# A change to a kernel

A Trainium2 kernel in Tile. Each change is traced through the code before it is run; then its result is given, and at the end why.

## The inputs

From the reference program:

~~~python
D_MODEL = 2048
BATCH = 1
SEQ = 512
DEPTH = 2
N_META = 16
GRID_W = 64
EPS = 1e-5
N_EVEN = (DEPTH + 1) // 2
N_ODD = DEPTH // 2
SSD_HEAD_DIM = 64
SSD_WIDTH = D_MODEL
SSD_HEADS = SSD_WIDTH // SSD_HEAD_DIM
SSD_GROUPS = 8
SSD_STATE = 128
SSD_GN = SSD_GROUPS * SSD_STATE
SSD_CONV = 5
SSD_CONV_CH = SSD_WIDTH + 2 * SSD_GN
CHUNK = 128
CONV_WIDTH = D_MODEL
CONV_KERNEL = 31
IN_E_SIZES = (SSD_WIDTH,
              SSD_WIDTH,
              SSD_GN,
              SSD_GN,
              SSD_HEADS,
              SSD_HEADS,
              CONV_WIDTH,
              CONV_WIDTH,
              CONV_WIDTH)
IN_E = sum(IN_E_SIZES)
OUT_E = SSD_WIDTH + CONV_WIDTH
NA_HEAD_DIM = 64
NA_WIDTH = D_MODEL
NA_HEADS = NA_WIDTH // NA_HEAD_DIM
NA_KH = 8
NA_KW = 16
IN_O = 4 * NA_WIDTH
kernel_name = "hybrid_ssd_conformer_natten_encoder"
_drawn_inputs = setup_inputs
def setup_inputs(seed: int = 0) -> dict:
    key = jax.random.key(seed)
    ks = jax.random.split(key, 24)
    f32 = jnp.float32
    ne, no = N_EVEN, N_ODD
    def nrm(k, shape, scale):
        return jax.random.normal(k, shape, f32) * scale
    dt0 = jnp.exp(jax.random.uniform(ks[6], (ne, 2, SSD_HEADS), f32, math.log(1e-3), math.log(1e-1)))
    return {
        "x": nrm(ks[0], (BATCH, SEQ, D_MODEL), 1.0),
        "meta_tokens": nrm(ks[1], (N_META, D_MODEL), 1.0),
        "e_norm_g": 1.0 + nrm(ks[2], (ne, D_MODEL), 0.02),
        "e_w_in": nrm(ks[3], (ne, D_MODEL, IN_E), D_MODEL ** -0.5),
        "e_conv_w": nrm(ks[4], (ne, SSD_CONV, SSD_CONV_CH), SSD_CONV ** -0.5),
        "e_conv_b": nrm(ks[5], (ne, SSD_CONV_CH), 0.02),
        "e_dt_bias": dt0 + jnp.log(-jnp.expm1(-dt0)),
        "e_A_log": jnp.log(jax.random.uniform(ks[7], (ne, 2, SSD_HEADS), f32, 1.0, 16.0)),
        "e_D": 1.0 + nrm(ks[8], (ne, SSD_HEADS), 0.1),
        "e_ssd_norm_g": 1.0 + nrm(ks[9], (ne, SSD_WIDTH), 0.02),
        "e_dw_w": nrm(ks[10], (ne, CONV_KERNEL, CONV_WIDTH), CONV_KERNEL ** -0.5),
        "e_dw_b": nrm(ks[11], (ne, CONV_WIDTH), 0.02),
        "e_ln_g": 1.0 + nrm(ks[12], (ne, CONV_WIDTH), 0.02),
        "e_ln_b": nrm(ks[13], (ne, CONV_WIDTH), 0.02),
        "e_w_out": nrm(ks[14], (ne, OUT_E, D_MODEL), OUT_E ** -0.5),
        "o_norm_g": 1.0 + nrm(ks[15], (no, D_MODEL), 0.02),
        "o_w_in": nrm(ks[16], (no, D_MODEL, IN_O), D_MODEL ** -0.5),
        "o_rpb": nrm(ks[17], (no, NA_HEADS, 2 * NA_KH - 1, 2 * NA_KW - 1), 0.1),
        "o_w_out": nrm(ks[18], (no, NA_WIDTH, D_MODEL), NA_WIDTH ** -0.5),
        "final_norm_g": 1.0 + nrm(ks[19], (D_MODEL,), 0.02),
    }
def setup_inputs(seed=0):
    import zlib
    import numpy as np
    out = dict(_drawn_inputs(seed))
    spreads = {}
    factors = {'e_norm_g': 3.063,
     'e_conv_b': 2.984,
     'e_ssd_norm_g': 4.989,
     'e_dw_b': 7.484,
     'e_ln_g': 8.0,
     'e_ln_b': 8.0,
     'o_norm_g': 8.0,
     'o_rpb': 8.0,
     'final_norm_g': 24.731,
     'e_D': 27.845}
    for name, (base, spread) in spreads.items():
        noise = np.random.default_rng([zlib.crc32(name.encode()), seed]).standard_normal(out[name].shape)
        drawn = base * np.exp(spread * noise) if base else spread * noise
        out[name] = __import__('jax').numpy.asarray(drawn.astype(out[name].dtype))
    for name, factor in factors.items():
        out[name] = (out[name] * factor).astype(out[name].dtype)
    return out
~~~

## The kernel

This version passes the check below. Parts that the changes do not touch are left out, as marked.

~~~python
from collections import deque
from contextlib import ExitStack
import numpy as np
import concourse.bacc as bacc
import concourse.bass as bass
import concourse.tile as tile
from concourse import mybir
from concourse._compat import with_exitstack
from concourse.bass_utils import run_bass_kernel_spmd
F32 = mybir.dt.float32
F32R = mybir.dt.float32r
AF = mybir.ActivationFunctionType
ALU = mybir.AluOpType
P = 128
D = 2048
KT = D // P
# ... lines 17 to 19 left out
S = 512
L = NM + S
HL = L // 2
GW = 64
GR = S // GW
# ... lines 25 to 58 left out
NORMF = 2
# ... lines 60 to 75 left out
def hybrid_encoder(ctx: ExitStack, tc: tile.TileContext, hT, win, wdt, wout, oin, oout, par, con,
# ... lines 77 to 79 left out
    cp = ctx.enter_context(tc.tile_pool(name="cp", bufs=1))
    ring = ctx.enter_context(tc.tile_pool(name="ring", bufs=16))
    wp = ctx.enter_context(tc.tile_pool(name="wp", bufs=3))
    tp = ctx.enter_context(tc.tile_pool(name="tp", bufs=2))
    dr = ctx.enter_context(tc.tile_pool(name="dr", bufs=1, space=bass.MemoryType.DRAM))
    pstack = ctx.enter_context(ExitStack())
    psp = [pstack.enter_context(tc.tile_pool(name="pp", bufs=2, space=bass.MemoryType.PSUM))]
    cst = cp.tile([P, NCON], F32, name="cst")
    prm = cp.tile([P, NPAR], F32, name="prm")
    nc.scalar.dma_start(prm[:, :KT], par[:, :KT])
    nc.scalar.dma_start(cst[:, CON["one"][0]:], con[:, CON["one"][0]:])
    def pool(**kw):
        return tc.tile_pool(reuse_waits="tile", **kw)
    def pr(n, a=0, b=None):
        lo, hi = PAR[n]
        return prm[:, lo + a:(hi if b is None else lo + b)]
    def cn(n):
        lo, hi = CON[n]
        return cst[:, lo:hi]
    ident = cn("id")
    ones = cn("one")
    def h2(ap):
        return ap.rearrange("p (a b) -> p a b", a=2)
    def tok(ap):
        return h2(ap)[:, :, NB:]
    yz_d = dr.tile([KT, P, L], F32, name="yz_d")
    cv_d = dr.tile([KT, P, L], F32, name="cv_d")
    pt_d = dr.tile([KT, P, L], F32, name="pt_d")
    yb_d = dr.tile([KT, P, L], F32, name="yb_d")
    t4_d = dr.tile([KH, P, HL], F32, name="t4_d")
    h1_d = dr.tile([KT, P, L], F32, name="h1_d")
    o_d = dr.tile([KT, P, S], F32, name="o_d")
    vqk_d = dr.tile([3 * KT, P, L], F32, name="vqk_d")
    panels = [wdt]
    glu = lambda i: [win[80 + i], win[64 + i]]
    gcut = [0, 1, 2, 3, 4, 6, 7, 8, 10]
    for g in range(NG):
        for i in range(gcut[g], gcut[g + 1]):
            panels += glu(i)
        panels += [win[32 + g], win[40 + g], win[16 + 2 * g], win[17 + 2 * g], win[2 * g], win[2 * g + 1]]
    for i in range(gcut[NG], KT):
        panels += glu(i)
    panels += [win[48 + m] for m in range(KT)]
    vqk = [(0, 0), (2, 0)] + [(1, p) for p in range(KT)] + [(k, p) for p in range(1, KT) for k in (0, 2)]
    base = (32, 0, 16)
    for seq in ([wout[0, (m + 2 * NORM) % KT] for m in range(KT)], [wout[1, m] for m in range(KT)], [oin[base[k] + p] for k, p in vqk]):
# ... lines 126 to 132 stand in the diff
    pend = deque()
    AHEAD = 3
    wx = [None, None]
    def load(a, hf, pool=None, tag="raw", bufs=3):
        raw = (pool or wp).tile([P, KH, a.shape[2]], F32, name=tag, tag=tag, bufs=bufs)
        nc.sync.dma_start(raw, a[:, hf * KH:(hf + 1) * KH, :])
        return raw
    class Entry:
        def __init__(self, get, issue=None, post=None):
            self.get, self.issue, self.post, self.issued = get, issue, post, False
        def early(self):
            if self.issue and not self.issued:
                self.issued = True
                self.issue()
    def block_ops(pa, pb, last=False):
        s = {}
        def start():
            s["y"] = load(pb, 0, wx[0], "wy", 2)
            nc.gpsimd.dma_start(s["y"], pb[:, KH:, :], accum_op=ALU.add)
        def keep(n, *a):
            s[n] = load(*a)
            return s[n]
        def sum2(o, a, b, op):
            return lambda: nc.vector.tensor_tensor(s[o], s[a], s[b], op=op)
        def second():
            s["d"] = load(pb, 1)
            return s["y"]
        def both():
            keep("a", pa, 0)
            return keep("b", pa, 1, wx[0], "wb", 1)
        def two():
            s["z"] = wx[0].tile([P, KH, P], F32, name="wy", tag="wy", bufs=2)
            sum2("z", "y", "a", ALU.add)()
            sum2("b", "b", "z", ALU.add)()
        def left():
            s["z"] = wx[0].tile([P, KH, P], F32, name="wy", tag="wy", bufs=2)
            sum2("z", "y", "a", ALU.add)()
        def third():
            s["d"] = load(pb, 1)
            return s["z"]
        def fourth():
            s["d"] = load(pb, 1)
            return s["a"]
        if last == 3:
            return [Entry(lambda: keep("a", pa, 0), start, sum2("a", "y", "a", ALU.add)),
                    Entry(lambda: keep("b", pa, 1, wx[0], "wb", 1), None, sum2("b", "b", "a", ALU.add)),
                    Entry(lambda: s["b"]),
                    Entry(fourth, None, sum2("a", "a", "d", ALU.subtract)),
                    Entry(lambda: s["a"]),
                    Entry(lambda: s["y"]),
                    Entry(lambda: s["d"])]
        if last == 2:
            return [Entry(lambda: keep("a", pa, 0), start, left),
                    Entry(lambda: keep("b", pa, 1, wx[0], "wb", 1), None, sum2("b", "b", "z", ALU.add)),
                    Entry(third, None, sum2("z", "z", "d", ALU.subtract)),
                    Entry(lambda: s["z"]),
                    Entry(lambda: s["d"]),
                    Entry(lambda: s["y"]),
                    Entry(lambda: s["b"])]
        if last:
            return [Entry(lambda: keep("d", pb, 1), start),
                    Entry(both, None, two),
                    Entry(lambda: s["b"], None, sum2("d", "z", "d", ALU.subtract)),
                    Entry(lambda: s["a"]),
                    Entry(lambda: s["d"]),
                    Entry(lambda: s["y"]),
                    Entry(lambda: s["z"])]
        return [Entry(lambda: s["y"], start),
                Entry(lambda: keep("a", pa, 0), None, sum2("y", "y", "a", ALU.add)),
                Entry(lambda: keep("b", pa, 1, wx[0], "wb", 1), None, sum2("b", "b", "y", ALU.add)),
                Entry(second, None, sum2("y", "y", "d", ALU.subtract)),
                Entry(lambda: s["y"]),
                Entry(lambda: s["b"]),
                Entry(lambda: s["d"])]
# ... lines 207 to 212 stand in the diff
        e = todo.popleft()
        e.early()
        pend.append((e.get(), e.post))
        for e in list(todo)[:EARLY]:
            if wx[0] is not None:
                e.early()
    def fetch():
        if todo and not pend:
            take()
        raw, post = pend.popleft()
        M = raw.shape[2]
        wh = wp.tile([P, KH, M], F32R, name="wh", tag="wh")
        wl = wp.tile([P, KH, M], F32R, name="wl", tag="wl")
        nc.scalar.activation(wh, raw, AF.Copy)
        def low():
            nc.vector.tensor_tensor(wl, raw, wh.bitcast(F32), op=ALU.subtract)
            halves.append((wh, wl, M))
            if post:
                post()
            if todo:
                take()
        return low
    def sproj(bt, evac, n=HL, order=ORD, bank=BANK, hook=None, mid=None, o=0):
        while len(halves) < AHEAD and (todo or pend):
            fetch()()
        banks = {}
        for i, b in enumerate(order):
            wh, wl, M = halves.popleft()
            new = bank[b] not in banks
            if new:
                banks[bank[b]] = wx[1].tile([P, 512], F32, name="pb", tag="pb")[:, :n]
            hs, ls, lo = bt[b]
            acc = banks[bank[b]]
            for k in range(KH):
                for j, (w, u) in enumerate(((wh, hs[k]), (wh, ls[k]), (wl, hs[k]))):
                    nc.tensor.matmul(acc, w[:, k, :], u[:, lo + o:lo + o + n], start=(new and k == 0 and j == 0),
                                     stop=(k == KH - 1 and j == 2), skip_group_check=not new)
                if mid and k == KH // 2:
                    mid(b)
            evac(b, acc, banks)
            if pend:
                fetch()()
            if hook:
                hook(i)
    def proj(hs, ls, lo=0, N=HL):
        nb = 1 if N > HL else 2
        while len(halves) < AHEAD and (todo or pend):
            fetch()()
        ps = None
        for hf in range(2):
            wh, wl, M = halves.popleft()
            if ps is None:
                ps = psp[0].tile([P, nb, 512], F32, name="ps", tag="ps")
            for k in range(KH):
                kk = hf * KH + k
# ... lines 268 to 271 left out
            if pend:
                fetch()()
# ... lines 274 to 288 left out
        ps = pool.tile([P, 2, 512], F32, name="cs", tag=tag)
# ... lines 290 to 293 left out
    def rstd_row(acc, n, cw, pool, tag, dst=None, nb=2, mid=None):
        m = n // cw
        ps = pool.tile([P, nb, 512], F32, name="cs", tag=tag)
        acc = acc if isinstance(acc, list) else [acc]
# ... lines 298 to 314 left out
        if dst is not None:
            for i, t in enumerate(rows):
                nc.vector.tensor_copy(h2(dst)[:, i * nb:(i + 1) * nb], t)
# ... lines 318 to 320 left out
    spare = [cp.tile([P, L + NM], F32, name=n) for n in ("accl", "accy")]
    accl, accy = (t[:, :L] for t in spare)
# ... lines 323 to 332 left out
    with ExitStack() as c0:
        psb = c0.enter_context(tc.tile_pool(name="psb", bufs=1, space=bass.MemoryType.PSUM))
        sp = c0.enter_context(tc.tile_pool(name="sp", bufs=1))
# ... lines 336 to 341 left out
        wd0 = load(wdt, 0)
        nc.sync.dma_start(first_x[:, 0], hT[0])
        wd1 = load(wdt, 1)
        todo.popleft()
        todo.popleft()
        todo.extendleft([Entry(lambda: wd1), Entry(lambda: wd0)])
        fetch()()
        for tag, n, bufs in (("T", 2, 2), ("T", 2, 2), ("cq", 2, 2), ("cq", 2, 2), ("xb", 4, 1), ("pv", 4, 1)):
            t = first_x if not raws else sp.tile([P, n, L], F32, name="hraw", tag=tag, bufs=bufs)
            for i in range(n):
# ... lines 352 to 354 left out
                raws.append(t[:, i])
                if k in (5, 10):
                    fetch()()
        nc.gpsimd.dma_start(cst[:, :CON["one"][0]], con[:, :CON["one"][0]])
        nc.gpsimd.dma_start(prm[:, KT:], par[:, KT:])
        for k in range(KT):
            h, l = split(raws[k], pr("eg", k, k + 1))
            us.append(h)
            ls.append(l)
        rs0h = h2(rs0)
        def squares(lo, hi):
            for k in range(lo, hi):
                ac, raw = (accy, accl)[k % 2], raws[k]
# ... lines 368 to 378 left out
        def conv5(ps, ct, tag, bufs):
            x = xp[xpi[0] % 2]
            xpi[0] += 1
            nc.vector.tensor_tensor(h2(x[:, 2:L + 2]), ps, rs0h, op=ALU.mult)
# ... lines 383 to 412 left out
        def first_glu():
# ... lines 414 to 418 left out
            nc.vector.tensor_tensor(h2(u[:, 15:L + 15]), pv0, h2(sg0), op=ALU.mult)
            bgc.append(conv31(0, u))
        sg0 = gp.tile([P, L], F32, name="sg", tag="sig", bufs=1)
        v0 = sp.tile([P, L], F32, name="v0", tag="xs", bufs=4)
        ps = proj(us, ls)
        nc.scalar.activation(h2(v0)[:J], ps, AF.Copy)
        squares(0, 8)
        ps = proj(us, ls)
        nc.scalar.activation(h2(sg0), ps, AF.Copy)
        squares(8, KT)
        pp0 = []
        rstd_row([accl, accy], L, CH, psb, "big", rs0, mid=lambda: pp0.append(proj(us, ls)))
# ... lines 431 to 435 left out
        first_b.append(conv5(pb0, 16, "bT", 1))
# ... lines 437 to 482 left out
        for nm, src in (("fcol", fc), ("dcol", dt), ("wcol", wd)):
# ... lines 484 to 488 left out
            cols.append(t)
        fcol, dcol, wcol = cols
        def ssd(g, bT, cT, xs, zs):
# ... lines 492 to 498 left out
            for mk in ("mu", "ml"):
# ... lines 500 to 503 left out
                cbs.append(cb)
# ... lines 505 to 532 left out
            for i in range(2):
                gs, cs = [], []
                for j in range(2):
# ... lines 536 to 539 left out
                    for d in range(2):
# ... lines 541 to 548 left out
                        nc.scalar.activation(h2(cq[:, d]), pf[:, :, :HL], AF.Exp)
# ... lines 550 to 561 left out
                    gs.append(T)
                    cs.append(cq)
                py = psb.tile([P, 2, 512], F32, name="py", tag="big")
                for c in range(NC):
                    sl = slice(c * CH, (c + 1) * CH)
                    terms = [[], []]
                    for j in range(2):
                        hs = slice((2 * i + j) * HD, (2 * i + j + 1) * HD)
                        terms[j].append((xb[:, c, hs], gs[j][:, 0, sl]))
                        if c > 0:
                            terms[j].append((pv[:, c - 1, 0, hs], cs[j][:, 0, sl]))
                        if c < NC - 1:
                            terms[j].append((pv[:, NC - 2 - c, 1, hs], cs[j][:, 1, sl]))
# ... lines 575 to 582 left out
                nc.vector.scalar_tensor_tensor(h2(y), h2(y), pr("dd", ti, ti + 1), py[:, :, :HL], op0=ALU.mult, op1=ALU.add)
                nc.vector.tensor_tensor(y, y, zs[i], op=ALU.mult)
                nc.gpsimd.dma_start(yz_d[ti], y)
                if ti == 0:
                    nc.scalar.activation(accy, y, AF.Square)
                else:
                    nc.scalar.activation(zs[i], y, AF.Square)
                    nc.vector.tensor_tensor(accy, accy, zs[i], op=ALU.add)
# ... lines 591 to 594 left out
        def glu_tile(i):
            ps = proj(us, ls)
            sg = gp.tile([P, L], F32, name="sg", tag="sig", bufs=1)
            nc.vector.tensor_tensor(h2(sg), ps, rs0h, op=ALU.mult)
# ... lines 599 to 604 left out
            nc.vector.tensor_tensor(h2(u[:, 15:L + 15]), ps, h2(sg), op=ALU.mult)
            bgc.append(conv31(i, u))
            step()
        for g in range(NG):
# ... lines 609 to 616 left out
            for i in range(2):
                xs.append(conv5(proj(us, ls), 2 * g + i, "xs", 4))
                step()
            for i in range(2):
                ps = proj(us, ls)
                zt = sp.tile([P, L], F32, name="zt", tag="zt", bufs=2)
                nc.vector.tensor_tensor(h2(zt), ps, rs0h, op=ALU.mult)
                nc.scalar.activation(zt, zt, AF.Silu)
                zs.append(zt)
                step()
            bgs.append(ssd(g, bT, cT, xs, zs))
# ... lines 628 to 633 left out
    def slot(name="srt"):
# ... lines 635 to 643 left out
    with ExitStack() as c1:
# ... lines 645 to 652 left out
        def ln():
            nc.vector.tensor_scalar_mul(h2(mu), colsum([accl], psb, "cs"), 1.0 / D)
            yield 600
            for i in range(KT):
# ... lines 657 to 659 left out
                xc.append(t)
                sq = tp.tile([P, L], F32, name="sq", tag="st", bufs=2)
                if i == 0:
                    nc.scalar.activation(acq, t, AF.Square)
                else:
                    nc.scalar.activation(sq, t, AF.Square)
                    nc.vector.tensor_tensor(acq, acq, sq, op=ALU.add)
# ... lines 667 to 678 left out
        for m in range(KT):
            ps = proj(us, ls)
            t = zb.tile([P, L], F32, name="zb", tag="zb")
            nc.vector.tensor_tensor(h2(t), ps, rs0h, op=ALU.mult)
            nc.scalar.activation(t, t, AF.Silu)
            zbs.append(t)
            if bgc:
                pump(bgc, 7000)
                if not bgc:
                    bgs.append(ln())
# ... lines 689 to 695 left out
    def load_pair(p, tk, tq, vT, bts, q):
        def two(ap, o, step, n):
            return bass.AP(tensor=ap.tensor, offset=ap.offset + o, ap=[list(ap.ap[0]), [step, 2], [1, n]])
# ... lines 699 to 704 left out
        q.dma_start(h2(tq), tok(vqk_d[3 * p + 1]))
# ... lines 706 to 709 left out
    with ExitStack() as c1:
        sr.append(c1.enter_context(pool(name="sr2", bufs=SRC)))
# ... lines 712 to 715 left out
        def fill(src, g, q=nc.gpsimd):
            hs, ls = [], []
            for k in range(KT):
                t = src(k) if k in near else ready.pop(k) if k in ready else stream(src(k), q)
                h, l = split(t, None if g is None else pr(g, k, k + 1))
                hs.append(h)
                ls.append(l)
# ... lines 723 to 730 left out
        def combos(src, g=None):
            ta, tb = [], []
            add = nc.vector.tensor_tensor
            for k in range(KH):
# ... lines 735 to 747 left out
                ta.append(a)
                tb.append(b)
                yield
            yield ta, tb
        def fourth(hs, ls):
            ts = deque()
            for k in range(0, KH + 4, 2):
                now = [ts.popleft() for _ in range(2 if k >= 4 else 0)]
                for kk in range(k, min(k + 2, KH)):
                    t = slot("sr4")
                    nc.gpsimd.dma_start(t[:, :HL], t4_d[kk])
                    ts.append((hs[kk][:, HL:], ls[kk][:, HL:], t[:, :HL]))
# ... lines 760 to 767 left out
        def merge(x, y, o):
            u = ev.tile([P, HL], F32, name="u2", tag="u2", bufs=2)[:, o:]
            x1, x2, y1, y2 = x[:, o:HL], x[:, HL + o:], y[:, o:HL], y[:, HL + o:]
            vv, st = nc.vector.tensor_tensor, nc.vector.scalar_tensor_tensor
            def evac(n, p, banks):
                if n == 1:
                    nc.scalar.activation(x1, p, AF.Copy)
                elif n == 2:
                    vv(x1, x1, p, op=ALU.add)
                elif n == 6:
                    nc.scalar.activation(u, p, AF.Copy)
                    vv(y2, u, banks["c"], op=ALU.add)
                elif n == 7:
                    st(y2, y2, -1.0, p, op0=ALU.mult, op1=ALU.subtract)
                elif n == 3:
                    vv(x2, u, p, op=ALU.add)
                elif n == 4:
                    st(y1, u, -1.0, p, op0=ALU.mult, op1=ALU.subtract)
            return evac
        def merge_first(x, y, o):
            u = ev.tile([P, HL], F32, name="u2", tag="u2", bufs=2)[:, o:]
            x1, x2, y1, y2 = x[:, o:HL], x[:, HL + o:], y[:, o:HL], y[:, HL + o:]
            vv, st = nc.vector.tensor_tensor, nc.vector.scalar_tensor_tensor
            def evac(n, p, banks):
                if n == 1:
                    nc.scalar.activation(x1, p, AF.Copy)
                elif n == 2:
                    vv(x1, x1, p, op=ALU.add)
                elif n == 6:
                    nc.scalar.activation(u, p, AF.Copy)
                    vv(x2, u, banks["c"], op=ALU.add)
                elif n == 7:
                    st(y2, u, -1.0, p, op0=ALU.mult, op1=ALU.subtract)
                elif n == 5:
                    vv(x2, x2, p, op=ALU.add)
                    vv(y2, y2, p, op=ALU.subtract)
                elif n == 4:
                    st(y1, u, -1.0, p, op0=ALU.mult, op1=ALU.subtract)
            return evac
        def merge_last(x, y):
            x1, x2, y1, y2 = x[:, :HL], x[:, HL:], y[:, :HL], y[:, HL:]
            vv, cp = nc.vector.tensor_tensor, nc.scalar.activation
            def evac(n, p, banks):
                if n == 4:
                    cp(y1, p, AF.Copy, scale=-1.0)
                elif n == 2:
                    cp(x1, p, AF.Copy)
                elif n == 3:
                    cp(x2, p, AF.Copy)
                elif n == 1:
                    vv(x1, x1, p, op=ALU.add)
                elif n == 7:
                    cp(y2, p, AF.Copy, scale=-1.0)
                    vv(y1, y1, p, op=ALU.subtract)
                elif n == 5:
                    vv(x2, x2, p, op=ALU.add)
                    vv(y2, y2, p, op=ALU.subtract)
                elif n == 6:
                    vv(x2, x2, p, op=ALU.add)
                    vv(y1, y1, p, op=ALU.subtract)
                    vv(y2, y2, p, op=ALU.subtract)
# ... lines 829 to 831 left out
        def following(src, g):
            def go(hs, ls):
                filling.append(fill(src, g))
                return filling[0]
            return go
        def phase(src, g, done, n2=KT // 2, after=None, pre=lambda m: None, skip=lambda m: 0):
# ... lines 838 to 849 left out
            for j in range(NORM, n2):
# ... lines 851 to 856 left out
                elif j < n2 - 1:
# ... lines 858 to 869 left out
        def done_a(m, t, ps):
            if m == 0:
                rstd_row(accy, L, CH, wx[1], "pb", rsa, 1)
            if t is None:
                t = ev.tile([P, L], F32, name="cx", tag="xy", bufs=3)
                nc.scalar.activation(h2(t), ps, AF.Copy)
            nc.vector.tensor_tensor(t, t, rsa, op=ALU.mult)
            k = (m + 2 * NORM) % KT
            if m >= 2 * NORM:
                r = res.pop(m)
# ... lines 880 to 882 left out
        acc1 = accy
# ... lines 884 to 891 left out
        def done_b(m, t, ps):
            r0, r1 = res.pop(m)
            if r1 is not None:
                nc.vector.tensor_tensor(r0, r0, r1, op=ALU.add)
            if t is None:
                nc.vector.tensor_tensor(h2(r0), h2(r0), ps, op=ALU.add)
# ... lines 898 to 901 left out
            nc.scalar.activation(h2(r1)[:, :, :NB], h2(r0[:, :NM]), AF.Copy)
            for i in range(2):
                nc.scalar.activation(tok(r1)[:, i].rearrange("p (c r) -> p r c", r=GR),
# ... lines 905 to 910 left out
            else:
                sq = tp.tile([P, L], F32, name="sq1", tag="st", bufs=2)
                nc.scalar.activation(sq, r1, AF.Square)
                nc.vector.tensor_tensor(acc1, acc1, sq, op=ALU.add)
        phase(lambda k: yb_d[k], None, done_b, after=following(lambda k: near.get(k, h1_d[k]), "og"), pre=pre_b)
        rs1, rsq = rs0, rsa
        def done_c(m, t, ps):
            if m == 0:
                rstd_row(acc1, L, CH, wx[1], "pb", rs1, 1)
                nc.vector.tensor_scalar_mul(rsq, rs1, -0.125)
            kind, p = vqk[m]
            cut = tok if kind == 1 else h2
            row = rsq if kind == 1 else rs1
# ... lines 924 to 928 left out
            if m == 4 * NORM:
                tq = tp.tile([P, L], F32, name="tq0", tag="st", bufs=2)[:, :S]
# ... lines 931 to 948 left out
    with ExitStack() as c2:
# ... lines 950 to 954 left out
        for w, (_, n, _, m) in enumerate(WIN):
            bms.append([ak.tile([P, n], F32, name=f"bm{w}{i}") for i in range(4)])
            for t in bms[w]:
                nc.gpsimd.memset(t[:, m:m + NM], 0.0)
        os_ = []
# ... lines 960 to 963 left out
        class Pair:
            def __init__(self, p):
# ... lines 966 to 968 left out
                else:
                    self.vT, self.tk = (ak.tile([P, L + NM], F32, name=n, tag=n, bufs=2) for n in ("vT", "tk"))
                    self.tq = ak.tile([P, S], F32, name="tq", tag="tq", bufs=2)
# ... lines 972 to 974 left out
            def high(self):
                self.kh, self.kl = (ak.tile([P, L + NM], F32R, name=n, tag=n, bufs=2) for n in ("kh", "kl"))
                self.qh, self.ql = (ak.tile([P, S], F32R, name=n, tag=n, bufs=2) for n in ("qh", "ql"))
                nc.scalar.activation(self.kh, self.tk, AF.Copy)
                nc.scalar.activation(self.qh, self.tq, AF.Copy)
            def low(self):
                for l, t, h in ((self.kl, self.tk, self.kh), (self.ql, self.tq, self.qh)):
                    nc.vector.tensor_tensor(l, t, h.bitcast(F32), op=ALU.subtract)
# ... lines 983 to 991 left out
            def bias(self):
                for w in (0, 3, 1, 2):
                    for a in range(2):
                        bm = bms[w][bmi[w] % 4]
                        bmi[w] += 1
                        for at, c0, n in WIN[w][2]:
                            bv = bass.AP(tensor=self.bt[a].tensor, offset=self.bt[a].offset + SOFF[w] - c0,
                                         ap=[list(self.bt[a].ap[0]), [-1, n], [-31, GR]])
# ... lines 1000 to 1032 left out
                    self.pm = ap.tile([NM, 2, 2, P], F32, name="pm", tag="pm", bufs=1)
                    self.po = psb.tile([P, 512], F32, name="po", tag="po", bufs=POB)
                pT = ap.tile([P, 8, P], F32, name="pT", tag="pT", bufs=2)
                pa = psb.tile([P, 512], F32, name="pa", tag="sm", bufs=SMB)
                for i in range(4):
                    w, c = FULL[i]
                    nc.tensor.transpose(pa[:, i * P:(i + 1) * P], sb[:, w, c:c + P], ident)
                pb = psb.tile([P, 512], F32, name="pb", tag="sm", bufs=SMB)
                for i in range(4, 6):
                    w, c = FULL[i]
                    nc.tensor.transpose(pb[:, (i - 4) * P:(i - 3) * P], sb[:, w, c:c + P], ident)
                nc.tensor.transpose(pb[:80, 2 * P:3 * P], sb[:, 0, 128:208], ident)
                nc.tensor.transpose(pb[:80, 3 * P:4 * P], sb[:, 3, 128:208], ident)
                for w, c in META:
                    nc.tensor.transpose(self.po[:NM, (2 * a + w - 1) * P:(2 * a + w) * P], sb[:, w, c:c + NM], ident)
                nc.vector.tensor_copy(pT[:, :4].rearrange("p i q -> p (i q)"), pa)
                nc.scalar.activation(pT[:, 4:6].rearrange("p i q -> p (i q)"), pb[:, :2 * P], AF.Copy)
                nc.scalar.activation(pT[:80, 6:8].rearrange("p i q -> p (i q)"), pb[:80, 2 * P:], AF.Copy)
                nc.vector.tensor_copy(self.pm[:, a].rearrange("p w q -> p (w q)"), self.po[:NM, 2 * a * P:2 * (a + 1) * P])
                self.pT[a] = pT
            def mix(self, o, zt=None):
                for w in range(NWIN):
                    nq = len(PLAN[w])
                    for q, it in enumerate(PLAN[w]):
                        for a in range(2):
                            hs = slice(a * HD, (a + 1) * HD)
                            if it is None:
                                lt, rt = self.vt[:NM, 5, hs], self.pm[:, a, w - 1]
                            else:
                                lt, rt = self.vt[:it[1], it[0], hs], self.pT[a][:it[1], it[2]]
                            nc.tensor.matmul(self.po[hs, w * P:(w + 1) * P], lt, rt, start=(q == 0), stop=(q == nq - 1))
                if zt is None:
                    nc.scalar.activation(o, self.po, AF.Copy)
                else:
                    nc.vector.tensor_tensor(o, self.po, zt, op=ALU.mult)
        def chunks(hs, ls, lo, order):
            ps = psp[0].tile([P, 1, 512], F32, name="ps", tag="ps")[:, 0]
            for hf in range(2):
                wh, wl, M = halves.popleft()
                for c in range(2):
                    for k in range(4 * c, 4 * c + 4):
                        kk = hf * KH + k
                        for j, (w, u) in enumerate(((wh, hs[kk]), (wh, ls[kk]), (wl, hs[kk]))):
                            nc.tensor.matmul(h2(ps) if lo is None else ps, w[:, k, :], tok(u) if lo is None else u[:, lo:lo + S], start=(kk == 0 and j == 0), stop=(kk == KT - 1 and j == 2))
# ... lines 1077 to 1099 stand in the diff
            for k in range(lo, hi):
                tg = tags[k % 7]
                if k < 2:
                    t = spare[k][:, :S]
                elif k < 4:
                    t = tp.tile([P, L], F32, name="ord", tag="st", bufs=2)[:, :S]
                else:
                    t = ak.tile([P, S if tg[-1] == "q" or tg[0] == "q" else L + NM], F32, name="ord", tag=tg, bufs=2)[:, :S]
                nc.sync.dma_start(t, o_d[k])
                rd.append(t)
        def refill(lo, hi):
            for k in range(lo, hi):
                h, l = split(rd[k] if k < KT - 4 else os_[k], n=S)
                hs2.append(h)
                ls2.append(l)
        eng = mybir.EngineType
        with tc.manual_schedule(engines={eng.PE, eng.DVE, eng.Activation, eng.Pool}):
            cur = Pair(0)
            cur.high()
            cur.low()
            cur.bias()
            while len(halves) < AHEAD and (todo or pend):
                fetch()()
            g = filler()
            next(g)
            cur.values()
            next(g)
            cur.scores((0, 3))
            fetch()()
            next(g)
            cur.scores((1, 2))
            next(g)
            for p in range(KT):
                nxt = Pair(p + 1) if p + 1 < KT else None
                o = ap.tile([P, S], F32, name="o", tag="o", bufs=4)
                os_.append(o)
                if p == 0:
                    cur.norm(0)
                    cur.norm(1)
                    gate = ak.tile([P, 1], F32, name="gate")
                    nc.gpsimd.tensor_copy(gate, cur.sb[1][:, NWIN - 1, 0:1])
                if p == 1:
                    nc.gpsimd.tensor_copy(gate, cur.sb[1][:, 2, 0:1])
                if nxt:
                    nxt.bias()
                else:
# ... lines 1146 to 1151 stand in the diff
                    nxt.high()
                low = fetch()
                next(g)
                if nxt:
                    nxt.low()
                else:
                    refill(4, 8)
                low()
                cur.turn(1)
                if nxt:
                    nxt.values()
                next(g)
                if nxt:
                    nxt.scores((0, 3))
                else:
# ... lines 1167 to 1175 stand in the diff
                    nxt.scores((1, 2))
                    if p == KT - 2:
                        refill(2, 4)
# ... lines 1179 to 1188 stand in the diff
            next(g)
            next(g)
            fetch()()
            next(g)
            next(g)
        hs, ls = hs2, ls2
    with ExitStack() as c3:
        psr = c3.enter_context(pool(name="pr", bufs=1, space=bass.MemoryType.PSUM))
        op = c3.enter_context(pool(name="op", bufs=NRES))
        fp = c3.enter_context(pool(name="fp", bufs=1))
# ... lines 1199 to 1205 stand in the diff
        t4s += [t[:, i * SH:(i + 1) * SH] for t in (rsa, rs0, prm[:, lo:]) for i in range(2)]
        def combos():
            ta, tb = [], []
            for k in range(KH):
                x, y = (fp.tile([P, S], F32, name="srf", tag="rr", bufs=7) for _ in range(2))
                nc.sync.dma_start(x, o_d[k])
                nc.sync.dma_start(y, o_d[KH + k])
                vv(x[:, :SH], x[:, :SH], x[:, SH:], op=ALU.subtract)
                vv(x[:, SH:], y[:, SH:], x[:, SH:], op=ALU.subtract)
                vv(y[:, SH:], y[:, SH:], x[:, :SH], op=ALU.add)
                vv(t4s[k], y[:, SH:], y[:, :SH], op=ALU.subtract)
                for t, src, tg in ((ta, x, "ta"), (tb, y[:, SH:], "tb")):
                    h, l = (fp.tile([P, src.shape[1]], F32R, name=tg, tag=tg, bufs=2 * KH) for _ in range(2))
                    if t is tb:
                        nc.scalar.activation(h, src, AF.Copy, scale=-1.0)
                        nc.vector.scalar_tensor_tensor(l, src, -1.0, h.bitcast(F32), op0=ALU.mult, op1=ALU.subtract)
                    else:
                        nc.scalar.activation(h, src, AF.Copy)
                        vv(l, src, h.bitcast(F32), op=ALU.subtract)
                    t.append((h, l))
                yield
            yield ta, tb
        fin = []
        gfirst = (2, 5, 8, 11)
        def square(m, t, lo=0, hi=S):
            if m in (0, 2 * NORMF):
                nc.scalar.activation((accy if m else accl)[:, :S], t, AF.Square)
            else:
                sq = tp.tile([P, L], F32, name="sq2", tag="st", bufs=2)[:, :S]
                nc.scalar.activation(sq[:, lo:hi], t[:, lo:hi], AF.Square)
                if m >= KT - 2 and lo:
                    sqs[1].append(sq)
# ... lines 1238 to 1244 stand in the diff
            if m < KT - NRES:
                nc.sync.dma_start(pt_d[m, :, :S], t)
        def residual(m):
            r = fp.tile([P, S], F32, name="rr", tag="rr", bufs=7)
            nc.gpsimd.dma_start(h2(r), tok(h1_d[m]))
            return r
        gen = combos()
        for m in range(2 * NORMF):
            r1 = residual(m)
            if m < 2:
                ps = first[m]
                if m:
                    fetch()()
            else:
                ps = proj(hs, ls, 0, S)
            t = op.tile([P, S], F32, name="fo", tag="o")
            vv(t, ps, r1, op=ALU.add)
            fin.append(t)
            square(m, t)
            after(m, t)
            for _ in range(KH // (2 * NORMF)):
                next(gen)
        ta, tb = next(gen)
        def fourth():
            for k in range(0, KH, 2):
                for kk in (k, k + 1):
                    h, l, t = hs[kk][:, SH:S], ls[kk][:, SH:S], t4s[kk]
                    nc.scalar.activation(h, t, AF.Copy)
                    vv(l, t, h.bitcast(F32), op=ALU.subtract)
                yield
        t1, t2, t3, t4 = ([a[i] for a in t] for t in (ta, tb) for i in range(2))
        bt = {1: (hs[:KH], ls[:KH], 0), 2: (hs[KH:], ls[KH:], 0), 3: (hs[KH:], ls[KH:], SH), 4: (hs[:KH], ls[:KH], SH),
              5: (t1, t2, 0), 7: (t1, t2, SH), 6: (t3, t4, 0)}
        gen = fourth()
        sum_, rhs_, sqs = {}, {}, [[], []]
        def sums(h):
            sum_[h] = psr.tile([P, 512], F32, name="cs", tag="r", bufs=2)
            for i in range(2):
                parts = [accl, accy] + sqs[h]
                for q, a in enumerate(parts):
                    nc.tensor.matmul(sum_[h][:, i:i + 1], a[:, h * SH + i * P:h * SH + (i + 1) * P], ones[:, 0:1],
                                     start=(q == 0), stop=(q == len(parts) - 1))
            if h == 0:
                invert(0)
        def invert(h):
            r = rhs_[h] = tp.tile([P, 8], F32, name="r8", tag="r8", bufs=2)
            nc.vector.tensor_scalar(r[:, :2], sum_[h][:, :2], 1.0 / D, EPS, op0=ALU.mult, op1=ALU.add)
            nc.scalar.activation(r[:, :2], r[:, :2], AF.Sqrt)
            nc.vector.reciprocal(r[:, :2], r[:, :2])
        rsf = rs0[:, :S]
        rows_ = []
        order = list(reversed(range(KT)))
        def row(h):
            ps = psp[0].tile([P, 1, 512], F32, name="ps", tag="ps")[:, 0, :SH]
            for i in range(2):
                nc.tensor.matmul(ps[:, i * P:(i + 1) * P], rhs_[h][:, i:i + 1].to_broadcast([P, P]), ident, start=True, stop=True)
            nc.scalar.activation(rsf[:, h * SH:(h + 1) * SH], ps, AF.Copy)
            return ps
        def scale(h, rw, ms, qs=(nc.sync, nc.sync)):
            for m in ms:
                t, g = fin[m][h], pr("fg", m, m + 1)
                if m in gfirst:
                    nc.gpsimd.tensor_tensor(t, t, rsf[:, h * SH:(h + 1) * SH], op=ALU.mult)
                else:
                    nc.vector.scalar_tensor_tensor(t, t, g, rw, op0=ALU.mult, op1=ALU.mult)
                qs[m % 2].dma_start(out[m][:, h * SH:(h + 1) * SH], t)
        for j in range(NORMF, KT // 2):
            last, first_ = j == KT // 2 - 1, j == NORMF
            rx, ry = residual(2 * j), residual(2 * j + 1)
            x, y = (op.tile([P, S], F32, name="fo", tag="o") for _ in range(2))
            fin += [x, y]
            u = fp.tile([P, SH], F32, name="u2", tag="u2", bufs=2)
            x1, x2, y1, y2, rx1, rx2, ry1, ry2 = (h for t in (x, y, rx, ry) for h in (t[:, :SH], t[:, SH:]))
            def evac(n, p, banks):
                next(gen, None)
                if n == 1:
                    vv(x1, p, rx1, op=ALU.add)
                elif n == 2:
                    vv(x1, x1, p, op=ALU.add)
                    if last:
                        square(2 * j, x, 0, SH)
# ... lines 1326 to 1343 stand in the diff
                        vv(y1, y1, p, op=ALU.subtract)
                elif n == 5:
                    if last:
                        sums(0)
                        vv(y2, y2, p, op=ALU.subtract)
                        vv(x2, x2, p, op=ALU.add)
                        square(2 * j + 1, y, SH, S)
                    elif first_:
                        vv(y2, y2, p, op=ALU.subtract)
                        vv(x2, x2, p, op=ALU.add)
                elif n == 3 and not first_:
                    vv(x2, x2, p, op=ALU.add)
                    if last:
                        square(2 * j, x, SH, S)
                elif n == 4:
                    vv(y1, y1, p, op=ALU.subtract)
                    if last:
                        square(2 * j + 1, y, 0, SH)
                        nc.scalar.activation(accl[:, S:S + 1], y[:, 0:1], AF.Abs)
                        nc.scalar.activation(accl[:, S:S + 1], accl[:, S:S + 1], AF.Sqrt)
                        for m in reversed(range(KT - NRES)):
                            fin[m] = [fp.tile([P, SH], F32, name="fa", tag="tb", bufs=2 * KH), None]
                            nc.sync.dma_start(fin[m][0], pt_d[m, :, :SH])
                        for m in range(KT - NRES, KT):
                            fin[m] = [fin[m][:, h * SH:(h + 1) * SH] for h in range(2)]
            def mid(b):
                if b == 3:
                    rows_.append(row(0))
                    scale(0, rows_[0], order[:4])
            if last:
                manual = c3.enter_context(tc.manual_schedule(engines={eng.PE, eng.DVE, eng.Activation}))
                sproj(bt, evac, SH, order=ORDT, bank=BANKT, mid=mid)
            elif first_:
                sproj(bt, evac, SH, order=ORDF, bank=BANKF)
            else:
                sproj(bt, evac, SH)
            if not last:
                for m, t in ((2 * j, x), (2 * j + 1, y)):
                    square(m, t)
                    after(m, t)
        for m in reversed(range(KT - NRES)):
            fin[m][1] = fp.tile([P, S], F32, name="fb", tag="ta", bufs=2 * KH)[:, :SH]
            nc.sync.dma_start(fin[m][1], pt_d[m, :, SH:S])
        sums(1)
# ... lines 1388 to 1414 left out
def layout(inp):
# ... lines 1416 to 1426 left out
    oout = pan(f["o_w_out"][0], KT)
# ... lines 1428 to 1442 left out
    return [hT, win, wdt, wout, oin, oout, par, _constants(), rpb]
_NAMES = ("hT", "win", "wdt", "wout", "oin", "oout", "par", "con", "rpb")
def kernel(**inputs):
# ... lines 1446 to 1448 left out
    out = nc.dram_tensor("out", (KT, P, S), F32, kind="ExternalOutput").ap()
# ... lines 1450 to 1454 left out
    return np.ascontiguousarray(o).reshape(1, S, D)
~~~

## The check

Each version is built for the chip and then run in the instruction-level simulator with its race detector on. The run must end, and the outputs must be finite and agree with the reference within bounds. A version can fail by a data race, a semaphore race, a deadlock, NaN or inf, wrong values, a read of memory that it has not written, or a refusal by the build. The simulator fills memory that was never written with NaN and refuses most reads of bytes that still belong to an earlier tile. Tile gives a tile its slot at its first write; tiles of one tag take their slots in the order in which the code first writes them, while other ready work may be reordered; a deadlock over slots is found when the kernel is built. The race detector takes semaphore waits and drains, with what follows from them, as order. Queue order serves between TensorE's matmuls and transposes, except in the row-tile case below; on another engine it does not order a compute instruction's write after an earlier compute instruction's read, whatever the distance. It also counts as data races, when nothing orders them, two engines on one PSUM bank and 32-partition quadrant, reads included; two matmuls from different row tiles of one tiling mode into one bank and quadrant; and two Pool instructions in which different Q7 cores both read or both write the same 16 partitions, the cores being counted from each operand's start partition. A wait on an engine's compute instruction covers its earlier compute instructions. Most reads of SBUF or PSUM bytes last written under another tensor's name are refused, padding included.

## Change 1, to the kernel above

~~~diff
--- before.py
+++ after.py
@@ -126,7 +126,7 @@
         panels += seq[:2 * NORM]
         panels += [(seq[2 * j], seq[2 * j + 1], 3 if j == NORM else int(2 * j + 2 == len(seq))) for j in range(NORM, len(seq) // 2)]
     panels += [oin[48 + p] for p in range(KT)]
-    panels += [oout[m] for m in range(2 * NORMF)]
+    panels += [[oout[0], oout[1]]] + [oout[m] for m in range(2, 2 * NORMF)]
     panels += [(oout[2 * j], oout[2 * j + 1], 3 if j == NORMF else 2 * (j == KT // 2 - 1)) for j in range(NORMF, KT // 2)]
     halves = deque()
     todo = deque()
@@ -207,6 +207,8 @@
     for a in panels:
         if isinstance(a, tuple):
             todo.extend(block_ops(*a))
+        elif isinstance(a, list):
+            todo.extend([Entry(lambda b=b, hf=hf: load(b, hf)) for hf in range(2) for b in a])
         else:
             todo.extend([Entry(lambda a=a, hf=hf: load(a, hf)) for hf in range(2)])
     def take():
@@ -1077,23 +1079,30 @@
                     yield ps
         hs2, ls2, zts = [], [], []
         first = [None, None]
+        scaled = []
+        def scale_z():
+            zt = ap.tile([P, S], F32, name="z1", tag="z1", bufs=3)
+            nc.vector.tensor_tensor(h2(zt), h2(scaled.pop()), tok(rs1), op=ALU.mult)
+            zts.append(zt)
         def filler():
             for p in range(KT):
                 for ps in chunks(us, ls, None, p):
+                    scaled[:] = [ps]
                     yield
-                zt = ap.tile([P, S], F32, name="z1", tag="z1", bufs=3)
-                nc.vector.tensor_tensor(h2(zt), h2(ps), tok(rs1), op=ALU.mult)
-                zts.append(zt)
+                if p < KT - 1:
+                    scale_z()
             gs = [chunks(hs2, ls2, 0, i) for i in range(2)]
-            for i in (0, 0, 0, 1, 1, 0, 1, 1):
+            for i in (0, 1) * 4:
                 first[i] = next(gs[i])
                 yield
         def silu(qq):
             for q in qq:
                 nc.scalar.activation(zts[q], zts[q], AF.Silu)
-                if q < KT - 1:
-                    (nc.gpsimd if q < KT - 2 else nc.vector).tensor_tensor(os_[q], os_[q], zts[q], op=ALU.mult)
-                    nc.sync.dma_start(o_d[q], os_[q])
+                if q < KT - 2:
+                    gated(q, nc.gpsimd)
+        def gated(q, e):
+            e.tensor_tensor(os_[q], os_[q], zts[q], op=ALU.mult)
+            nc.sync.dma_start(o_d[q], os_[q])
         tags = ("vT", "tq", "tk", "kl", "kh", "qh", "ql")
         rd = []
         def reload(lo, hi):
@@ -1146,6 +1155,8 @@
                     reload(4, 12)
                 if p:
                     cur.norm(0)
+                    if not nxt:
+                        scale_z()
                     cur.norm(1)
                 cur.turn(0)
                 if nxt:
@@ -1167,9 +1178,11 @@
                     refill(8, 12)
                 if p == KT - 2:
                     reload(0, 4)
-                low = fetch()
+                if nxt:
+                    low = fetch()
                 next(g)
-                low()
+                if nxt:
+                    low()
                 if p == KT - 2:
                     refill(0, 2)
                 if nxt:
@@ -1179,10 +1192,14 @@
                     cur.mix(o)
                 else:
                     silu((KT - 2, KT - 1))
+                    gated(KT - 2, nc.vector)
                     refill(12, 14)
                     cur.mix(o, zts[p])
-                if p % 2 == 0 and p:
+                    fetch()()
+                if p % 2 == 0 and 0 < p < KT - 2:
                     silu((p - 2, p - 1))
+                elif p == KT - 3:
+                    silu((p - 1, p))
                 next(g)
                 cur = nxt
             refill(14, 16)
@@ -1199,7 +1216,7 @@
         wx[1] = c3.enter_context(pool(name="psf", bufs=4, space=bass.MemoryType.PSUM))
         wx[0] = c3.enter_context(pool(name="wf", bufs=1))
         SH = S // 2
-        vv, gg = nc.vector.tensor_tensor, nc.gpsimd.tensor_tensor
+        vv = nc.vector.tensor_tensor
         nc.sync.dma_start(o_d[KT - 1], os_[KT - 1])
         lo = PAR["cw"][0]
         t4s = [fp.tile([P, SH], F32, name=f"t4{i}") for i in range(2)]
@@ -1238,7 +1255,7 @@
                 elif m < 2 * NORMF or m >= KT - 2:
                     vv(accl[:, lo:hi], accl[:, lo:hi], sq[:, lo:hi], op=ALU.add)
                 else:
-                    gg(accy[:, :S], accy[:, :S], sq, op=ALU.add)
+                    vv(accy[:, :S], accy[:, :S], sq, op=ALU.add)
         def after(m, t):
             if m in gfirst:
                 nc.scalar.activation(t, t, AF.Identity, scale=pr("fg", m, m + 1))
@@ -1326,18 +1343,18 @@
                 elif n == 6:
                     nc.scalar.activation(u, p, AF.Copy)
                     if last:
-                        gg(y1, ry1, u, op=ALU.subtract)
-                        gg(y2, ry2, u, op=ALU.subtract)
-                        gg(x2, u, rx2, op=ALU.add)
+                        vv(y1, ry1, u, op=ALU.subtract)
+                        vv(y2, ry2, u, op=ALU.subtract)
+                        vv(x2, u, rx2, op=ALU.add)
                         return
-                    gg(x2, u, rx2, op=ALU.add)
+                    vv(x2, u, rx2, op=ALU.add)
                     if first_:
                         vv(x2, x2, banks["c"], op=ALU.add)
-                        gg(y2, ry2, u, op=ALU.subtract)
+                        vv(y2, ry2, u, op=ALU.subtract)
                     else:
                         vv(y2, u, banks["c"], op=ALU.add)
-                        gg(y2, ry2, y2, op=ALU.subtract)
-                    gg(y1, ry1, u, op=ALU.subtract)
+                        vv(y2, ry2, y2, op=ALU.subtract)
+                    vv(y1, ry1, u, op=ALU.subtract)
                 elif n == 7:
                     vv(y2, y2, p, op=ALU.subtract)
                     if last:
~~~

### Trace

1. Hunks in order.
- Panels: `oout[0]` and `oout[1]` become one inner list, queued by a new branch as (b0,h0), (b1,h0), (b0,h1), (b1,h1). This touches `todo`, and tags `raw`, `wh`, `wl`.
- Filler: `scaled` and `scale_z` take over the z scaling (tag `z1`, 3 slots). The tail order becomes `(0, 1) * 4`. `silu` gates q < 14 and `gated` is split out.
- Loop at p = 15: `scale_z()` between `norm(0)` and `norm(1)`, the second fetch moved after `mix`, and `gated(14, vector)`. At p = 13 `silu((12, 13))` replaces the call at p = 14.
- Last phase: `gg` is removed, and its `accy` sum and the n == 6 combinations go to `vv`.

2. Does the list branch catch a wrong panel? `panels += glu(i)` and `panels += seq[:2 * NORM]` extend with elements, so only `[[oout[0], oout[1]]]` leaves a list inside. The lambda binds `b=b, hf=hf`. Four entries replace four, so later positions in `todo` are unchanged, and the two `popleft` calls still remove the `wdt` entries.

3. Do pops match loads? `chunks` pops one half per hf and yields once per c (`yield ps` sits inside `for c`), giving four yields. Numbering `next(g)`: 4 before the loop, then 4 per p. After p = 14 that makes 64, exactly 16 chunks. Nexts 65 to 68 fall in p = 15 and 69 to 72 after the loop. The tail 0,1,0,1,0,1,0,1 pops at 65 (0h0), 66 (1h0), 69 (0h1), 70 (1h1). That is the load order. Had the old order (0h0, 0h1) stayed, weights would be swapped; it does not.

4. Is a half present at each pop? Three are filled first, plus one `fetch()()` after the second next. Each of p = 0..14 appends 2 and pops 2. First trip: at next 5 four are appended and the third is popped. After p = 14: 34 appended, 32 popped. At p = 15, next 65 pops the 33rd and `low()` appends the 35th. Next 66 pops the 34th. The fetch after `mix` appends the 36th; next 69 pops the 35th, next 70 the 36th. The deque is empty then, not short. The following `fetch()()` appends the 37th, `oout[2]` h0. In the last phase the m == 1 fetch makes 38, and `proj` at m = 2 tops up to three before popping.

5. Can the `wh`/`wl` slots deadlock under the manual order? With 3 slots, half n reuses half n-3.
- Half 35 reuses 32, last used at next 64: earlier in program order.
- Half 36 reuses 33. The new order uses 33 at nexts 65 and 67, and the fetch stands after next 67. Left at its old place before next 67 it would have waited for a later matmul.
- Half 37 reuses 34, used at 66 and 68; that fetch follows next 70.
- Half 38 reuses 35 (69, 71) and half 39 reuses 36 (70, 72); both come after the loop.
Every wait points backwards.

6. Are the `hs2` entries present? Nexts 65 and 66 need 0..3, supplied by `refill(0, 2)` and `refill(2, 4)` at p = 14. Nexts 67 and 68 need 4..7, from `refill(4, 8)` after 65. Nexts 69 and 70 need 8..11, from `refill(8, 12)` after 66. Nexts 71 and 72 need 12..15, from `refill(12, 14)` and `refill(14, 16)`. `chunks` holds the same list object, so growth is seen.

7. Does the z scaling read the right PSUM tile? `scaled[:] = [ps]` is set at each yield. For p < 15 `scale_z()` runs on resumption, as the old lines did. For p = 15 the tile is complete at next 64, and `scale_z()` at p = 15 comes before next 65. `if p < KT - 1` prevents a second pop. Shapes: `h2` of [P, 512] is 2 x 256, and `tok(rs1)` is 264 - 8 = 256 wide. One PSUM operand only.

8. Do the `ps` slots suffice? The old tail also held both `first` tiles open, so at least two slots exist. With two, gs0 takes chunk 14's slot (scaled at next 61) and gs1 takes chunk 15's, whose reader `scale_z` is already placed. Is interleaving two open accumulation groups a hazard? The Trainium skill's PSUM page says a second first matmul spoils a group only in the same bank and quadrant. Each tile [P, 1, 512] fp32 fills its own bank, and `start` is set only at kk == 0 of each.

9. `z1` has 3 slots, so zt q reuses q-3. `silu` runs at p = 2, 4, ..., 12 for pairs (0,1) to (10,11), at p = 13 for (12,13), at p = 15 for (14,15).
- zt3 at p = 3 needs zt0, gated at p = 2.
- zt13 at p = 13 needs zt10, gated at p = 12.
- zt14 needs zt11, gated at p = 12.
- zt15 needs zt12, gated at p = 13.
Is zt13 written when `silu((12, 13))` runs? Next 57, first in p = 13, scales it. `os_[13]` is written by `cur.mix(o)` before that call. Every q from 0 to 13 is gated once, 14 once by the Vector engine, and 15 inside `mix`.

10. `o` has 4 slots. os 15 reuses os 11, gated and stored at p = 12. `refill(12, 14)` reads `os_[12]` and `os_[13]` after their gating at p = 13. `reload` takes k < 12 only, each stored in `o_d` by p = 12, before p = 14. For `refill(14, 16)`, `gated(14, nc.vector)` and `mix` stand before it.

11. Do the added Pool products at p = 13 clash? Both operands and output start at partition 0, so each core keeps to its own partitions. The silu result from the Scalar engine precedes each in program order, so no cycle forms.

12. The `gg` to `vv` moves: `u`, `rx2`, `ry1`, `ry2`, `y2`, `accy` and `sq` all lie in SBUF, start at partition 0 and are fp32. The Trainium skill's Vector page warns of two SBUF inputs starting in different quadrants; here they are equal. It also warns that the drain does not cover a same-engine read after write, as in `vv(y2, u, banks["c"])` then `vv(y2, ry2, y2)`. These are ordinary tile accesses, not a critical section, so Tile tracks the dependence and emits the wait. Operand order and signs are unchanged: `ry2 - (u + c)`, `u - rx2`, `ry1 - u`.

13. In the last block the Vector order is manual. The three combinations wait for `u` (Scalar copy of a finished bank) and for `rx`, `ry` loads issued before `sproj`; the `rr` slots were released by earlier instructions. No wait points forward. The `accy` sum is reached for m = 5..13 only, outside the manual block, and `sums` reads it later as a tracked access.

14. Does any use of `gg` survive? None is printed. Lines 1388 to 1414 are left out and may lie in that scope; nothing printed shows a use there, and `scale` names `nc.gpsimd` directly.

15. Weighing: no fault follows from the printed lines. The riskiest new access is half 36 overwriting half 33, which the interleaved tail now reads until next 67; it is closed by `fetch()()` after `cur.mix(o, zts[p])`. Next is `zts[15]` in slot 12, closed by `silu((p - 1, p))` at p = 13. The forecast is a pass.

Verdict before the run: it passes the check (chance of passing: 88 in 100).

### Result

The version passed the check. It also gave the right result on a Trainium2 chip.

## Why change 1 passed

A near version deadlocked:

~~~text
DeadlockException: Deadlock detected!
Tile raw_28909 (needed by I-28910, InstDMACopy from kernel.py::138) is waiting for a slot of tag 'raw' (without tag= or offset=, a tile's tag is its name) of pool 'wp' (bufs=3); all of that tag's slots are held by raw_28600, raw_28758, raw_28859.
Tile z1_28699 (needed by I-28700, InstTensorTensor from kernel.py::1085) is waiting for a slot of tag 'z1' (without tag= or offset=, a tile's tag is its name) of pool 'ap' (bufs=3); all of that tag's slots are held by z1_28018, z1_28256, z1_28488.
If the tiles on a line above must be live at the same time, raise bufs= for their tag or give some of them another tag.
[cut]
~~~

From that version to this one:

~~~diff
--- before.py
+++ after.py
@@ -1099,5 +1099,5 @@
             for q in qq:
                 nc.scalar.activation(zts[q], zts[q], AF.Silu)
-                if q < KT - 4:
+                if q < KT - 2:
                     gated(q, nc.gpsimd)
         def gated(q, e):
@@ -1193,11 +1193,12 @@
                 else:
                     silu((KT - 2, KT - 1))
-                    for q in (KT - 4, KT - 3, KT - 2):
-                        gated(q, nc.vector)
+                    gated(KT - 2, nc.vector)
                     refill(12, 14)
                     cur.mix(o, zts[p])
                     fetch()()
-                if p % 2 == 0 and p:
+                if p % 2 == 0 and 0 < p < KT - 2:
                     silu((p - 2, p - 1))
+                elif p == KT - 3:
+                    silu((p - 1, p))
                 next(g)
                 cur = nxt
~~~

The place most easily broken is tag `z1` with `bufs=3`. `zts[15]` takes the slot of `zts[12]`. Its first write is now `scale_z()` at p = 15, between `cur.norm(0)` and `cur.norm(1)`. The slot is free only once `gated(12, ...)` has read `zts[12]`. Here `elif p == KT - 3: silu((p - 1, p))` with `if q < KT - 2: gated(q, nc.gpsimd)` puts that read at p = 13, before the write.

The near version ran `silu((12, 13))` at p = 14 without gating, since it had `if q < KT - 4`. It gated 12, 13 and 14 on the Vector engine late in p = 15, after `scale_z()`. That engine is in `tc.manual_schedule`, so the scaling waits for a slot that only a later instruction on its own engine frees. The message reports the wait for `z1_28699`, a tensor_tensor from `kernel.py::1085`. The three named holders are likely `zts[12]`, `zts[13]` and `zts[14]`; it prints no indices. The `raw` line is likely a follow-on of the same stop: `load` waits for readers queued behind it.

The deciding rule comes from the code and the message: in a manual order, a slot's last reader on the same engine must stand before its next first write.

The trace in hindsight. The forecast was right, and step 9 decided it: "zt15 needs zt12, gated at p = 13", the same tag on which the near version deadlocked. One detail of step 12 is false: it gives `u - rx2`, but the line is `vv(x2, u, rx2, op=ALU.add)`, so `x2` is `u + rx2`. The operation is the same before and after the change, so the step's conclusion that the signs are unchanged stands. Recounted: 4 + 15 * 4 = 64 nexts after p = 14; 34 halves appended and 32 popped; half 36 reuses 33, last read at next 67, before `fetch()()`.

Step 15 ranks half 36 above `z1`; the near version's message points to `z1`, while a deadlock from the half 36 placement is not run. Step 14 rested on left-out lines, and step 8 inferred the slot count of `ps` from the old tail. The pass settles both doubts for the simulator, and the right result on the chip supports the Vector ordering of step 12.

To carry over. When a manually scheduled write to a rotating tag is moved, or the last readers of its tiles are deferred, find for each new tile the tile `bufs` places earlier and check that its last reader stands before the new first write.
